# A change to a kernel

A Trainium2 kernel in Tile. Each change is traced through the code before it is run; then its result is given, and at the end why.

## The inputs

From the reference program:

~~~python
D_MODEL = 2048
BATCH = 1
SEQ = 512
DEPTH = 1
CTX_LEN = 256
GRID_W = 64
MIX_WIDTH = D_MODEL
MLSTM_HEAD_DIM = 128
MLSTM_HEADS = (MIX_WIDTH // 2) // MLSTM_HEAD_DIM
MLSTM_WIDTH = MLSTM_HEADS * MLSTM_HEAD_DIM
MLSTM_CHUNK = 128
DIFF_V_DIM = 128
DIFF_QK_DIM = DIFF_V_DIM // 2
DIFF_HEADS = (MIX_WIDTH - MLSTM_WIDTH) // DIFF_V_DIM
DIFF_WIDTH = DIFF_HEADS * DIFF_V_DIM
ROPE_FREQS = DIFF_QK_DIM // 4
ROPE_BASE = 10000.0
Q_BLOCK = 128
D_FF = 5632
CONV_W = 3
N_MOD = 6
EPS = 1e-6
OFF_MQ = 0
OFF_MK = MLSTM_WIDTH
OFF_MV = 2 * MLSTM_WIDTH
OFF_MO = 3 * MLSTM_WIDTH
OFF_MG = 4 * MLSTM_WIDTH
OFF_DQ = OFF_MG + 4 * MLSTM_HEADS
OFF_DK = OFF_DQ + DIFF_HEADS * 2 * DIFF_QK_DIM
OFF_DV = OFF_DK + DIFF_HEADS * 2 * DIFF_QK_DIM
IN_COLS = OFF_DV + DIFF_WIDTH
kernel_name = "hybrid_mlstm_diffattn_convffn_dit_block"
~~~

The reference program's inputs, by name, type and shape:

~~~text
x: float32 [1, 512, 2048]
c: float32 [1, 2048]
ctx: float32 [1, 256, 2048]
c_ctx: float32 [2048]
w_mod: float32 [1, 2048, 12288]
b_mod: float32 [1, 12288]
g_pre_mix: float32 [1, 2048]
g_post_mix: float32 [1, 2048]
w_in: float32 [1, 2048, 7200]
b_gate: float32 [1, 4, 8]
conv_qk_w: float32 [1, 3, 2048]
conv_qk_b: float32 [1, 2048]
g_mlstm: float32 [1, 1024]
lambda_q1: float32 [1, 64]
lambda_k1: float32 [1, 64]
lambda_q2: float32 [1, 64]
lambda_k2: float32 [1, 64]
g_diff: float32 [1, 128]
w_out: float32 [1, 2048, 2048]
g_pre_ffn: float32 [1, 2048]
g_post_ffn: float32 [1, 2048]
w_up: float32 [1, 2048, 11264]
conv_ffn_w: float32 [1, 3, 11264]
conv_ffn_b: float32 [1, 11264]
w_down: float32 [1, 5632, 2048]
~~~

## The kernel

This version passes the check below. Parts that the changes do not touch are left out, as marked.

~~~python
from contextlib import ExitStack
import concourse.bass as bass
import concourse.tile as tile
from concourse import mybir
F32 = mybir.dt.float32
F32R = mybir.dt.float32r
AF = mybir.ActivationFunctionType
ALU = mybir.AluOpType
AX = mybir.AxisListType
PSUM = bass.MemoryType.PSUM
DRAM = bass.MemoryType.DRAM
P = 128
D = 2048
KT = 16
TL = 512
TC = 256
TA = TL + TC
NH = 8
DFF = 5632
NFF = DFF // P
EPS = 1e-6
LAM_INIT = 0.8 - 0.6
QS = 64 ** -0.5
KS = 128 ** -0.5
MQ, MK, MV, MO, DQ, DK, DV = 0, 8, 16, 24, 32, 40, 48
MG = 56
# ... lines 27 to 33 stand in the diff
    for n, w in layout:
        out[n] = (off, off + w)
# ... lines 36 to 42 stand in the diff
    ("ident", 128), ("mf", 128), ("mb", 128), ("ones", 128), ("sel", 2),
])
class Prog:
    def __init__(self, tc, I, out):
# ... lines 47 to 66 stand in the diff
    def mm3(self, ps, whi, wlo, ahi, alo, start, stop):
        mm = self.nc.tensor.matmul
        mm(ps, whi, ahi, start=start, stop=False)
        mm(ps, whi, alo, start=False, stop=False)
        mm(ps, wlo, ahi, start=False, stop=stop)
    def setup(self, ctx):
# ... lines 73 to 80 stand in the diff
        self.ps_mm = e(tc.tile_pool(name="ps_mm", bufs=2, space=PSUM))
        self.ps_cx = e(tc.tile_pool(name="ps_cx", bufs=1, space=PSUM))
        self.ps_big = e(tc.tile_pool(name="ps_big", bufs=1, space=PSUM))
        self.ps_sm = e(tc.tile_pool(name="ps_sm", bufs=3, space=PSUM))
        self.dram = e(tc.tile_pool(name="scr", bufs=1, space=DRAM))
        self.cols = self.p_c.tile([P, NCOLS], F32, name="cols")
        self.tabs = self.p_c.tile([P, NTABS], F32, name="tabs")
        nc.sync.dma_start(self.cols, I["cols"])
        nc.sync.dma_start(self.tabs, I["tabs"])
        self.ident = self.T("ident")
        self.ones = self.T("ones")
        self.mhalf = self.p_c.tile([P, 8], F32, name="mhalf")
        nc.vector.memset(self.mhalf, -0.5)
    def C(self, n):
        a, b = COLS[n]
        return self.cols[:, a:b]
    def T(self, n):
        a, b = TABS[n]
        return self.tabs[:, a:b]
    def rstd(self, dst, ss, n, scale):
        nc = self.nc
        nc.vector.tensor_scalar(dst, ss, scale, EPS, ALU.mult, ALU.add)
# ... lines 103 to 114 stand in the diff
        pss = self.ps_sm.tile([P, 512], F32, tag="sm", name=name + "_ss")
        for j in range(n):
# ... lines 117 to 142 stand in the diff
        nc.tensor.matmul(pc[:, 2:4], res[:, 128:256], self.T("sel"), start=True, stop=True)
        a = self.C("bA")
        nc.vector.tensor_scalar(self.modc[:, kt, 0:2], pc[:, 0:2], a[:, 2 * kt:2 * kt + 1], None, ALU.add)
        nc.vector.tensor_scalar(self.modc[:, kt, 2:4], pc[:, 2:4], self.bA1[:, kt:kt + 1],
                                self.C("gpm")[:, kt:kt + 1], ALU.add, ALU.mult)
    def modulate_in(self, kt, which, x, rb, w, hi, lo):
        nc = self.nc
        s = self.modc[:, kt, 2 + which:3 + which]
        sh = self.modc[:, kt, which:which + 1]
        nc.vector.tensor_tensor(x, x, rb[:, :w], ALU.mult)
        nc.scalar.activation(hi, x, AF.Identity, bias=sh, scale=s)
        nc.vector.tensor_scalar(x, x, s, sh, ALU.mult, ALU.add)
        nc.vector.tensor_tensor(lo, x, hi.bitcast(F32), ALU.subtract)
    def modb_steps(self):
        nc, I = self.nc, self.I
        for q in range(4):
            for cc in range(4):
                acc = self.slot("macc")
                for kg in range(4):
                    raw = self.p_raw.tile([P, 2048], F32, tag="raw", name="raw")
                    nc.sync.dma_start(raw, I["wmB"][q, cc, kg])
                    for j in range(4):
                        kc = kg * 4 + j
                        c = self.csil[:, kc, 0:1]
                        r = raw[:, j * 512:(j + 1) * 512]
                        if kc == 0:
# ... lines 169 to 206 stand in the diff
        nc.vector.memset(self.csil, 0.0)
        nc.vector.scalar_tensor_tensor(th, th, 1.0, c2, ALU.add, ALU.mult)
        nc.vector.tensor_scalar(self.csil[:, :, 0:2], th, 0.5, None, ALU.mult)
        nc.vector.tensor_scalar(self.bA1, self.C("bA").rearrange("p (k j) -> p k j", j=2)[:, :, 1], 1.0, None, ALU.add)
        lam = self.C("lam").rearrange("p (a b) -> p a b", b=64)
        lt = self.p_s.tile([P, 2, 64], F32, tag="lt", name="lt")
        l2 = self.p_s.tile([P, 2], F32, tag="l2", name="l2")
        nc.vector.tensor_tensor(lt, lam[:, 0::2, :], lam[:, 1::2, :], ALU.mult)
        nc.vector.reduce_sum(l2, lt, axis=AX.X)
# ... lines 216 to 251 stand in the diff
            nc.sync.dma_start(t.rearrange("p (k t) -> p k t", k=2), I["cT"][k // 2])
            cxs += [t[:, :TC], t[:, TC:]]
        rbc = self.rms_bcast(cxs, TC, "rc")
        self.chl = []
        for kt in range(KT):
# ... lines 257 to 298 stand in the diff
        pa = self.p_at1
        self.cos = self.slot("cos")
        self.sin = self.slot("sin")
        nc.gpsimd.dma_start(self.cos, self.I["rope"][0])
        nc.gpsimd.dma_start(self.sin, self.I["rope"][1])
        self.cw = pa.tile([P, 16, 4], F32, name="cw")
        c = self.C("cqk").rearrange("p (a b) -> p a b", b=4)
        nc.vector.tensor_scalar(self.cw[:, 0:8, :], c[:, 0:8, :], 0.5, None, ALU.mult)
        nc.vector.tensor_scalar(self.cw[:, 8:16, :], c[:, 8:16, :], 0.5 * KS, None, ALU.mult)
        self.gml = pa.tile([P, 8], F32, name="gml")
        nc.vector.tensor_scalar(self.gml, self.C("gml"), 0.5, None, ALU.mult)
        self.gdf = pa.tile([P, 1], F32, name="gdf")
        nc.vector.tensor_scalar(self.gdf, self.C("gdf"), 1.0 - LAM_INIT, None, ALU.mult)
    def gates(self, psl, psc):
        nc = self.nc
        R = 40
        bg = self.C("bg")
        pg = self.p_s
        if True:
            def g(name):
                return self.p_a3.tile([R, TA], F32, tag="a3", name=name)
# ... lines 320 to 348 left out
            ml = pg.tile([R, 6], F32, name="g_ml")
# ... lines 350 to 377 left out
                ps = self.ps_sm.tile([P, 512], F32, tag="sm", name="gt")
# ... lines 379 to 393 left out
        nc.scalar.activation(dst, src, AF.Identity, bias=w[:, 3:4], scale=w[:, 1:2])
        nc.vector.scalar_tensor_tensor(dst[:, 1:n], src[:, 0:n - 1], w[:, 0:1], dst[:, 1:n], ALU.mult, ALU.add)
        nc.vector.scalar_tensor_tensor(dst[:, 0:n - 1], src[:, 1:n], w[:, 2:3], dst[:, 0:n - 1], ALU.mult, ALU.add)
    def mlstm_qko(self, h):
        nc = self.nc
        q = self.slot("q")
        self.conv3(q, self.acc.pop(MQ + h), self.cw[:, h, :], TL)
        th = self.slot("qth")
        nc.scalar.activation(th, q, AF.Tanh)
        nc.vector.scalar_tensor_tensor(q, th, 1.0, q, ALU.add, ALU.mult)
        self.q = q
        to = self.acc.pop(MO + h)
        nc.scalar.activation(to, to, AF.Tanh, scale=0.5)
        nc.vector.tensor_scalar(to, to, 1.0, self.gml[:, h:h + 1], ALU.add, ALU.mult)
        self.to = to
        self.mrow, self.wrow = [], []
        for d in range(2):
            for i, lst in ((0, self.mrow), (1, self.wrow)):
                t = self.slot("row")
                nc.gpsimd.dma_start(t, self.row_d[i, d, h:h + 1, :].broadcast_to([P, TL]))
                lst.append(t)
    def mlstm_k(self, h, psl, psc):
        nc = self.nc
        k = self.p_a3.tile([P, 774], F32, tag="a3", name="k")
        th = self.p_a3.tile([P, 774], F32, tag="a3", name="kth")
        w = self.cw[:, 8 + h, :]
        self.conv3(k[:, 0:TC], psc, w, TC)
        self.conv3(k[:, TC:TA], psl, w, TL)
        nc.scalar.activation(th[:, :TA], k[:, :TA], AF.Tanh, scale=1.0 / KS)
        nc.vector.scalar_tensor_tensor(k[:, :TA], th[:, :TA], 1.0, k[:, :TA], ALU.add, ALU.mult)
        self.k = k
        ps = self.ps_big.tile([P, 1024], F32, tag="big", name="kt")
        for j in range(6):
            nc.tensor.transpose(ps[:, j * P:(j + 1) * P], k[:, j * P:(j + 1) * P], self.ident)
        self.kw = []
        for d in range(2):
            t = self.p_a3.tile([P, 774], F32, tag="a3", name="kw")
            r = 32 * d + h
            tv = t[:, :TA].rearrange("p (c d) -> p c d", d=P)
            pv = ps[:, :TA].rearrange("p (c d) -> p c d", d=P)
            for (a, b, s) in (((0, 5, 0),) if d == 0 else ((0, 2, 4), (3, 6, 1))):
                nc.vector.tensor_tensor(tv[:, a:b, :], pv[:, a:b, :],
                                        self.wscol[:, s:s + b - a, r:r + 1].broadcast_to([P, b - a, P]), ALU.mult)
            self.kw.append(tv)
    def v_nat(self, psl, psc, w):
        nc = self.nc
        vt = self.p_a3.tile([P, 774], F32, tag="a3", name="vt")
        nc.scalar.copy(vt[:, 0:TC], psc)
        nc.scalar.copy(vt[:, TC:TA], psl)
        ps = self.ps_big.tile([P, 1024], F32, tag="big", name="vtp")
        for j in range(6):
            nc.tensor.transpose(ps[:, j * P:(j + 1) * P], vt[:, j * P:(j + 1) * P], self.ident)
        v = self.p_a3.tile([P, 6, 129], F32, tag="a3", name="v")
# ... lines 447 to 450 left out
    def mlstm_v(self, h, psl, psc):
        self.v = self.v_nat(psl, psc, 129)
    def mlstm_rest(self, h):
        nc = self.nc
        q, k, v = self.q, self.k, self.v
        C = []
        for d in range(2):
            kw = self.kw[d]
            c = self.p_cst.tile([P, 4, 129], F32, tag="cst", name="cst")
            order = (2, 3, 4, 5) if d == 0 else (5, 4, 3, 2)
            ps = self.ps_sm.tile([P, 512], F32, tag="sm", name="st")
# ... lines 462 to 464 left out
            for i in range(3):
                blk = order[i]
                col = blk if d == 0 else blk - 2
                ps = self.ps_sm.tile([P, 512], F32, tag="sm", name="st")
                nc.tensor.matmul(ps[:, :129], kw[:, blk, :], v[:, blk, :], start=True, stop=True)
                nc.vector.scalar_tensor_tensor(c[:, i + 1, :], c[:, i, :], self.dec[:, d, h, col:col + 1],
                                               ps[:, :129], ALU.mult, ALU.add)
            C.append(c)
        pss = self.ps_sm.tile([P, 512], F32, tag="sm", name="s")
        for j in range(4):
            nc.tensor.matmul(pss[:, j * P:(j + 1) * P], k[:, TC + j * P:TC + (j + 1) * P], q[:, j * P:(j + 1) * P],
                             start=True, stop=True)
        pw, qw = [], []
        for d in range(2):
            w = self.mrow[d]
            m = self.T("mf") if d == 0 else self.T("mb")
            for j in range(4):
                col = 2 + j if d == 0 else j
                nc.vector.scalar_tensor_tensor(w[:, j * P:(j + 1) * P], self.mrow[d][:, j * P:(j + 1) * P],
                                               self.acol[:, col, 32 * d + h:32 * d + h + 1], m,
                                               ALU.subtract, ALU.max)
            nc.scalar.activation(w, w, AF.Exp, scale=-1.0)
            nc.vector.tensor_tensor(w, pss, w, ALU.mult)
            pw.append(w)
            t = self.wrow[d]
# ... lines 490 to 496 stand in the diff
            js = slice(j * P, (j + 1) * P)
            for d in range(2):
                o = po[:, d * 129:(d + 1) * 129]
                st = j if d == 0 else 3 - j
                nc.tensor.matmul(o, pw[d][:, js], v[:, 2 + j, :], start=True, stop=False)
                nc.tensor.matmul(o, qw[d][:, js], C[d][:, st, :], start=False, stop=True)
            den = self.p_s.tile([P, 2], F32, tag="den", name="den")
            fl = self.p_s.tile([P, 2], F32, tag="fl", name="fl")
            nc.vector.tensor_copy(fl[:, 0:1], self.flcol[:, 2 + j, h:h + 1])
            nc.vector.tensor_copy(fl[:, 1:2], self.flcol[:, j, 32 + h:33 + h])
            pd = po[:, 128:387:129]
            pd = po[:, :258].rearrange("p (a b) -> p a b", b=129)[:, :, 128]
            nc.vector.scalar_tensor_tensor(den, pd, -1.0, fl, ALU.mult, ALU.max)
            nc.vector.tensor_tensor(den, pd, den, ALU.max)
# ... lines 511 to 517 stand in the diff
        pt = self.ps_sm.tile([P, 512], F32, tag="sm", name="ht")
        for j in range(4):
            nc.tensor.transpose(pt[:, j * P:(j + 1) * P], hn[:, j * P:(j + 1) * P], self.ident)
        nc.vector.tensor_tensor(self.to, pt, self.to, ALU.mult)
        self.put_mix(h, self.to)
    def rope(self, dst, src):
        nc = self.nc
        t = self.slot("rot")
        nc.vector.stream_shuffle(t, src, [i ^ 16 for i in range(32)])
        nc.vector.tensor_tensor(t, t, self.sin, ALU.mult)
        nc.vector.tensor_tensor(dst, src, self.cos, ALU.mult)
        nc.vector.tensor_tensor(dst, dst, t, ALU.add)
    def diff_q(self, h):
        a = self.acc.pop(DQ + h)
        self.rope(a, a)
        self.dq = a
    def diff_k(self, h, psl, psc):
        nc = self.nc
        k = self.p_a3.tile([P, 774], F32, tag="a3", name="dk")
        nc.scalar.copy(k[:, 0:TC], psc)
        nc.scalar.copy(k[:, TC:TA], psl)
        self.rope(k[:, TC:TA], k[:, TC:TA])
        self.dk = k
    def diff_v(self, h, psl, psc):
        self.dv = self.v_nat(psl, psc, P)
    def diff_rest(self, h):
# ... lines 544 to 550 stand in the diff
            pr = []
            z = self.p_s.tile([P, 2], F32, tag="z", name="z")
            mx = self.p_s.tile([P, 2], F32, tag="mx", name="mx")
            for c in range(2):
                cs = slice(64 * c, 64 * c + 64)
                ps = self.ps_big.tile([P, 1024], F32, tag="big", name="sc")
                nc.tensor.matmul(ps[:, 0:512], q[cs, ts], k[cs, 0:512], start=True, stop=True)
                nc.tensor.matmul(ps[:, 512:TA], q[cs, ts], k[cs, 512:TA], start=True, stop=True)
                nc.vector.reduce_max(mx[:, c:c + 1], ps[:, :TA], axis=AX.X)
                nc.vector.tensor_scalar(mx[:, c:c + 1], mx[:, c:c + 1], -QS, None, ALU.mult)
                p = self.p_a3.tile([P, 774], F32, tag="a3", name="p")
                nc.scalar.activation(p[:, :TA], ps[:, :TA], AF.Exp, bias=mx[:, c:c + 1], scale=QS, accum_out=z[:, c:c + 1])
                pr.append(p)
            rz = self.p_s.tile([P, 2], F32, tag="rz", name="rz")
            cf = self.p_s.tile([P, 1], F32, tag="cf", name="cf")
            nc.vector.reciprocal(rz, z)
            nc.vector.scalar_tensor_tensor(cf, rz[:, 1:2], z[:, 0:1], self.nlam, ALU.mult, ALU.mult)
            nc.vector.scalar_tensor_tensor(pr[0][:, :TA], pr[1][:, :TA], cf, pr[0][:, :TA], ALU.mult, ALU.add)
            pt = self.ps_big.tile([P, 1024], F32, tag="big", name="pt")
            for j in range(6):
                nc.tensor.transpose(pt[:, j * P:(j + 1) * P], pr[0][:, j * P:(j + 1) * P], self.ident)
            pT = self.p_a3.tile([P, 774], F32, tag="a3", name="pT")
            nc.scalar.copy(pT[:, :TA], pt[:, :TA])
            po = self.ps_sm.tile([P, 512], F32, tag="sm", name="do")
# ... lines 575 to 581 stand in the diff
        pt = self.ps_sm.tile([P, 512], F32, tag="sm", name="ot")
        for j in range(4):
            nc.tensor.transpose(pt[:, j * P:(j + 1) * P], on[:, j * P:(j + 1) * P], self.ident)
        m = self.slot("mixd")
        nc.scalar.activation(m, pt, AF.Copy, scale=self.gdf)
        self.put_mix(8 + h, m)
    def put_mix(self, k, t):
        if k % 8 < 6:
# ... lines 590 to 693 stand in the diff
                nc.scalar.activation(u, u, AF.Silu)
                v = self.up(2 * f + 1)
                nc.vector.tensor_tensor(u, u, v, ALU.mult)
# ... lines 697 to 722 stand in the diff
    import numpy as np
    import concourse.bacc as bacc
    from concourse.bass_utils import run_bass_kernel_spmd
    f32 = np.float32
    A = {k: np.asarray(v) for k, v in inputs.items()}
    con = np.ascontiguousarray
    def colt(v):
        return v.reshape(-1, P).T
    arrays = {}
    x, cx = A["x"][0], A["ctx"][0]
    arrays["xT"] = con(x.T.reshape(KT, P, TL))
    arrays["xn"] = con(x.reshape(4, P, D))
    arrays["cT"] = con(cx.T.reshape(KT // 2, 2, P, TC).transpose(0, 2, 1, 3))
    wm = A["w_mod"][0].reshape(KT, P, 6, KT, P)
    arrays["wmA"] = con(wm[:, :, 0:2].transpose(3, 1, 0, 2, 4)).reshape(KT, P, KT * 256)
    wb = A["w_mod"][0].reshape(4, 4, P, 6, 4, 512)[:, :, :, 2:6]
    arrays["wmB"] = con(wb.transpose(3, 4, 0, 2, 1, 5)).reshape(4, 4, 4, P, 2048)
    wi = A["w_in"][0]
    g0 = 4 * 1024
    wmain = np.concatenate([wi[:, :g0], wi[:, g0 + 32:]], axis=1)
    wt = wmain.reshape(KT, P, 56, P).transpose(2, 1, 0, 3)
    wg = np.zeros((D, P), f32)
    for i, r in enumerate((0, 64, 32, 96)):
        wg[:, r:r + 8] = wi[:, g0 + 8 * i:g0 + 8 * i + 8]
# ... lines 747 to 768 stand in the diff
    put("bg", bg)
    cq = np.concatenate([A["conv_qk_w"][0], A["conv_qk_b"][0][None]], axis=0)
    put("cqk", cq.reshape(4, 16, P).transpose(2, 1, 0))
    put("gml", colt(A["g_mlstm"][0]))
    put("gdf", A["g_diff"][0])
    cf = np.concatenate([A["conv_ffn_w"][0], A["conv_ffn_b"][0][None]], axis=0)
    put("cff", cf.reshape(4, 2, NFF, P).transpose(3, 2, 1, 0))
    lam = np.concatenate([A["lambda_q1"][0], A["lambda_k1"][0], A["lambda_q2"][0], A["lambda_k2"][0]])
    put("lam", np.broadcast_to(lam, (P, 256)))
    arrays["cols"] = cols
    tabs = np.zeros((P, NTABS), f32)
    i = np.arange(P)
    tv = {
        "ident": np.eye(P), "ones": np.ones((P, P)),
        "mf": np.where(i[:, None] <= i[None, :], 0.0, 1e30),
        "mb": np.where(i[:, None] >= i[None, :], 0.0, 1e30),
        "sel": (i[:, None] % 32 == np.arange(2)[None, :]),
# ... lines 786 to 797 left out
    I = {}
    arrays = {f"in_{k}": v for k, v in arrays.items()}
    for k, v in arrays.items():
        I[k[3:]] = nc.dram_tensor(k, v.shape, mybir.dt.from_np(v.dtype), kind="ExternalInput").ap()
# ... lines 802 to 806 left out
~~~

## The check

Each version is built for the chip and then run in the instruction-level simulator with its race detector on. The run must end, and the outputs must be finite and agree with the reference within bounds. A version can fail by a data race, a semaphore race, a deadlock, NaN or inf, wrong values, a read of memory that it has not written, or a refusal by the build. The simulator fills memory that was never written with NaN and refuses most reads of bytes that still belong to an earlier tile. Tile gives a tile its slot at its first write; tiles of one tag take their slots in the order in which the code first writes them, while other ready work may be reordered; a deadlock over slots is found when the kernel is built. The race detector takes semaphore waits and drains, with what follows from them, as order. Queue order serves between TensorE's matmuls and transposes, except in the row-tile case below; on another engine it does not order a compute instruction's write after an earlier compute instruction's read, whatever the distance. It also counts as data races, when nothing orders them, two engines on one PSUM bank and 32-partition quadrant, reads included; two matmuls from different row tiles of one tiling mode into one bank and quadrant; and two Pool instructions in which different Q7 cores both read or both write the same 16 partitions, the cores being counted from each operand's start partition. A wait on an engine's compute instruction covers its earlier compute instructions. Most reads of SBUF or PSUM bytes last written under another tensor's name are refused, padding included.

## Change 1, to the kernel above

~~~diff
--- before.py
+++ after.py
@@ -27,7 +27,7 @@
 FIRST = [MQ, MQ + 1, MQ + 2, MQ + 3, MO, MO + 1, MO + 2, MO + 3, DQ, DQ + 1, DQ + 2, DQ + 3]
 KB = 2
 NKB = KT // KB
-CONST_COLS = {}
+MIXG = [[0, 1, 2, 3], [8, 9, 10, 11], [4, 5, 12, 13], [6, 7, 14, 15]]
 def _cols(layout):
     off = 0
     out = {}
@@ -36,7 +36,7 @@
         off += w
     return out, off
 COLS, NCOLS = _cols([
-    ("c2", 32), ("bA", 32), ("bBc", 32), ("gpm", 16), ("gpf", 16),
+    ("c2", 32), ("bA", 32), ("gpm", 16),
     ("bg", 1), ("cqk", 64), ("gml", 8), ("gdf", 1), ("cff", 88 * 4), ("lam", 256),
 ])
 TABS, NTABS = _cols([
@@ -47,20 +47,27 @@
         self.tc, self.nc, self.I, self.out = tc, tc.nc, I, out
     def slot(self, name, dt=F32):
         return self.p_slot.tile([P, 512], dt, tag="slot", name=name)
-    def load_w(self, src, n):
+    def load_w(self, src, n, act=False):
         raw = self.p_raw.tile([P, 2048], F32, tag="raw", name="raw")
         self.nc.sync.dma_start(raw[:, :n], src)
         his, los = [], []
-        for j in range(0, n, 512):
-            hi = self.p_w.tile([P, 512], F32R, tag="whi", name="whi")
-            lo = self.p_w.tile([P, 512], F32R, tag="wlo", name="wlo")
-            self.split(hi, lo, raw[:, j:j + 512])
+        if act:
+            bh, bl = self.act("wact"), self.act("wact")
+        for j in range(n // 512):
+            if act:
+                hi, lo = bh[:, j, :], bl[:, j, :]
+            else:
+                hi = self.p_w.tile([P, 512], F32R, tag="whi", name="whi")
+                lo = self.p_w.tile([P, 512], F32R, tag="wlo", name="wlo")
+            self.split(hi, lo, raw[:, j * 512:(j + 1) * 512])
             his.append(hi)
             los.append(lo)
         def get(o, w):
             p, q = o // 512, o % 512
             return his[p][:, q:q + w], los[p][:, q:q + w]
         return get
+    def act(self, name):
+        return self.p_act.tile([P, 4, 512], F32R, tag="act", name=name)
     def split(self, hi, lo, src):
         self.nc.scalar.copy(hi, src)
         self.nc.vector.tensor_tensor(lo, src, hi.bitcast(F32), ALU.subtract)
@@ -73,8 +80,8 @@
         nc, tc, I = self.nc, self.tc, self.I
         e = ctx.enter_context
         self.p_c = e(tc.tile_pool(name="const", bufs=1))
-        self.p_slot = e(tc.tile_pool(name="slots", bufs=36))
-        self.p_act = e(tc.tile_pool(name="acts", bufs=32))
+        self.p_slot = e(tc.tile_pool(name="slots", bufs=30))
+        self.p_act = e(tc.tile_pool(name="acts", bufs=8))
         self.p_raw = e(tc.tile_pool(name="raw", bufs=2))
         self.p_w = e(tc.tile_pool(name="w", bufs=4))
         self.p_s = e(tc.tile_pool(name="small", bufs=2))
@@ -103,12 +110,14 @@
         nc.gpsimd.tensor_tensor(dst, dst, self.mhalf[:, :n], ALU.pow)
     def rms_bcast(self, xs, w, name):
         nc = self.nc
-        acc = self.slot(name + "_acc")
+        def tmp(n):
+            return self.p_st.tile([P, 512], F32, tag=n, name=name + n, bufs=2 if n in ("rsq", "rrb") else 1)
+        acc = tmp("racc")
         for k in range(KT):
             if k == 0:
                 nc.scalar.activation(acc[:, :w], xs[0], AF.Square)
             else:
-                sq = self.slot(name + "_sq")
+                sq = tmp("rsq")
                 nc.scalar.activation(sq[:, :w], xs[k], AF.Square)
                 nc.vector.tensor_tensor(acc[:, :w], acc[:, :w], sq[:, :w], ALU.add)
         n = w // P
@@ -117,26 +126,26 @@
             nc.tensor.matmul(pss[:, j:j + 1], acc[:, j * P:(j + 1) * P], self.ones[:, 0:1], start=True, stop=True)
         r = self.p_s.tile([P, 4], F32, tag="r4", name=name + "_r")
         self.rstd(r[:, :n], pss[:, :n], n, 1.0 / D)
-        dg = self.slot(name + "_dg")
+        dg = tmp("rdg")
         for j in range(n):
             nc.vector.tensor_scalar(dg[:, j * P:(j + 1) * P], self.ident, r[:, j:j + 1], None, ALU.mult)
         psb = self.ps_sm.tile([P, 512], F32, tag="sm", name=name + "_b")
         nc.tensor.matmul(psb[:, :w], self.ones, dg[:, :w], start=True, stop=True)
-        rb = self.slot(name + "_rb")
+        rb = tmp("rrb")
         nc.scalar.copy(rb[:, :w], psb[:, :w])
         return rb
     def mod_a(self, kt):
         nc, I = self.nc, self.I
         ps = self.ps_big.tile([P, 1024], F32, tag="big", name="mod")
         for half in range(2):
-            raw = self.p_raw.tile([P, 2048], F32, tag="raw", name="raw")
+            raw = self.p_mr.tile([P, 2048], F32, tag="mraw", name="mraw")
             nc.sync.dma_start(raw, I["wmA"][kt, :, half * 2048:(half + 1) * 2048])
             for j in range(8):
                 kc = half * 8 + j
                 q = kc % 4
                 nc.tensor.matmul(ps[32 * q:32 * q + 32, :256], self.csil[:, kc, :], raw[:, j * 256:(j + 1) * 256],
                                  start=kc < 4, stop=kc >= 12, skip_group_check=True, tile_position=(0, 32 * q))
-        res = self.slot("mod_res")
+        res = self.p_st.tile([P, 256], F32, tag="mres", name="mres")
         nc.scalar.copy(res[:, :256], ps[:, :256])
         pc = self.ps_cx.tile([P, 512], F32, tag="cx", name="modc")
         nc.tensor.matmul(pc[:, 0:2], res[:, 0:128], self.T("sel"), start=True, stop=True)
@@ -169,38 +178,28 @@
                             nc.vector.tensor_scalar(acc, r, c, None, ALU.mult)
                         else:
                             nc.vector.scalar_tensor_tensor(acc, r, c, acc, ALU.mult, ALU.add)
-                    yield
-                pc = self.ps_cx.tile([P, 512], F32, tag="cx", name="modc2")
-                ks = slice(cc * 4, cc * 4 + 4)
-                if q in (1, 2):
-                    for j in range(4):
-                        nc.tensor.matmul(pc[:, j:j + 1], acc[:, j * P:(j + 1) * P], self.ones[:, 0:1], start=True, stop=True)
-                    b = self.C("bBc")[:, (q - 1) * 16 + cc * 4:(q - 1) * 16 + cc * 4 + 4]
-                    if q == 1:
-                        nc.vector.tensor_tensor(self.sh2[:, ks], pc[:, :4], b, ALU.add)
-                    else:
-                        nc.vector.tensor_tensor(self.s2[:, ks], pc[:, :4], b, ALU.add)
-                        nc.vector.scalar_tensor_tensor(self.s2[:, ks], self.s2[:, ks], 1.0, self.C("gpf")[:, ks], ALU.add, ALU.mult)
-                else:
-                    g = 0 if q == 0 else 1
-                    cs = slice(cc * 512, (cc + 1) * 512)
-                    rb, rg = self.slot("rb"), self.slot("rg")
-                    nc.gpsimd.dma_start(rb[0:1, :], I["rows"][g:g + 1, cs])
-                    nc.gpsimd.dma_start(rg[0:1, :], I["rows"][2 + g:3 + g, cs])
-                    nc.tensor.matmul(pc[0:1, :], self.ones[:, 0:1], acc, start=True, stop=True)
-                    nc.vector.tensor_tensor(rb[0:1, :], pc[0:1, :], rb[0:1, :], ALU.add)
-                    nc.vector.tensor_tensor(rb[0:1, :], rb[0:1, :], rg[0:1, :], ALU.mult)
-                    nc.gpsimd.dma_start(self.gg_d[g:g + 1, cs], rb[0:1, :])
+                    if kg < 3:
+                        yield
+                pc = self.ps_sm.tile([P, 512], F32, tag="sm", name="modr")
+                cs = slice(cc * 512, (cc + 1) * 512)
+                rb = self.slot("rb")
+                nc.gpsimd.dma_start(rb[0:1, :], I["rows"][q:q + 1, cs])
+                nc.tensor.matmul(pc[0:1, :], self.ones[:, 0:1], acc, start=True, stop=True)
+                nc.vector.tensor_tensor(rb[0:1, :], pc[0:1, :], rb[0:1, :], ALU.add)
+                if q != 1:
+                    rg = self.slot("rg")
+                    nc.gpsimd.dma_start(rg[0:1, :], I["rows"][4 + q:5 + q, cs])
+                    nc.vector.scalar_tensor_tensor(rb[0:1, :], rb[0:1, :], 1.0 if q == 2 else 0.0, rg[0:1, :], ALU.add, ALU.mult)
+                nc.gpsimd.dma_start(self.gg_d[q:q + 1, cs], rb[0:1, :])
+                yield
     def phase_in(self):
         nc, I = self.nc, self.I
         pc = self.p_c
         self.modc = pc.tile([P, KT, 4], F32, name="modc_sb")
         self.bA1 = pc.tile([P, KT], F32, name="bA1")
         self.csil = pc.tile([P, KT, 32], F32, name="csil")
-        self.sh2 = pc.tile([P, KT], F32, name="sh2")
-        self.s2 = pc.tile([P, KT], F32, name="s2")
         self.nlam = pc.tile([P, 1], F32, name="nlam")
-        self.gg_d = self.dram.tile([2, D], F32, name="gg_d")
+        self.gg_d = self.dram.tile([4, D], F32, name="gg_d")
         c2 = self.C("c2").rearrange("p (k j) -> p k j", j=2)
         th = self.p_s.tile([P, KT, 2], F32, tag="cth", name="cth")
         nc.scalar.activation(th, c2, AF.Tanh, scale=0.5)
@@ -216,36 +215,93 @@
         nc.scalar.activation(l2, l2, AF.Exp)
         nc.vector.tensor_tensor(self.nlam, l2[:, 1:2], l2[:, 0:1], ALU.subtract)
         nc.vector.tensor_scalar(self.nlam, self.nlam, -LAM_INIT, None, ALU.add)
+        self.steps = self.modb_steps()
+        self.nstep = 0
+        self.mix = [None] * KT
+        self.mix_d = self.dram.tile([KT, P, TL], F32, name="mix_d")
+        self.acc_d = self.dram.tile([48, P, TL], F32, name="acc_d")
+        self.acc = {}
+        with self.tc.tile_pool(name="start", bufs=2) as self.p_st, \
+                self.tc.tile_pool(name="mraw", bufs=3) as self.p_mr:
+            self.startup()
+            for base in (MQ, MO, DQ):
+                self.lat_tile(base + 4)
+            self.spill([b + h for h in (1, 2, 3, 4) for b in (MQ, MO, DQ)])
+            self.context()
+        with self.tc.tile_pool(name="at1", bufs=1) as self.p_at1, \
+                self.tc.tile_pool(name="cst", bufs=2) as self.p_cst, \
+                self.tc.tile_pool(name="a3", bufs=11) as self.p_a3:
+            self.attn_setup()
+            psl, psc = self.proj(MG, True)
+            self.gates(psl, psc)
+            for h in range(NH):
+                for base in (MQ, MO, DQ):
+                    if h >= 5:
+                        self.lat_tile(base + h)
+                    elif h >= 1:
+                        t = self.slot("accr")
+                        nc.gpsimd.dma_start(t, self.acc_d[base + h])
+                        self.acc[base + h] = t
+                self.mlstm_qko(h)
+                if h % 2 == 0:
+                    self.step(48)
+                self.mlstm_k(h, *self.proj(MK + h, True))
+                self.mlstm_v(h, *self.proj(MV + h, True))
+                self.mlstm_rest(h)
+                self.diff_q(h)
+                self.diff_k(h, *self.proj(DK + h, True))
+                self.diff_v(h, *self.proj(DV + h, True))
+                self.diff_rest(h)
+    def step(self, limit):
+        if self.nstep < limit:
+            self.nstep += 1
+            next(self.steps, None)
+    def lat_tile(self, m):
+        ps, _ = self.proj(m, False)
+        self.acc[m] = self.slot("acc")
+        self.nc.scalar.copy(self.acc[m], ps)
+    def spill(self, ms):
+        for m in ms:
+            self.nc.gpsimd.dma_start(self.acc_d[m], self.acc.pop(m))
+    def startup(self):
+        nc, I = self.nc, self.I
         xs = []
         for k in range(KT):
             t = self.slot("xT")
             nc.sync.dma_start(t, I["xT"][k])
             xs.append(t)
         rb = self.rms_bcast(xs, TL, "rx")
-        self.lhi, self.llo = [], []
-        acc = {}
+        self.ah = [self.act("lhi") for _ in range(4)]
+        self.al = [self.act("llo") for _ in range(4)]
+        def prep(kt):
+            self.mod_a(kt)
+            hi, lo = self.hl(kt)
+            self.modulate_in(kt, 0, xs[kt], rb, TL, hi, lo)
+        for kt in range(KB):
+            prep(kt)
+        n = 0
         for kb in range(NKB):
-            for kt in range(kb * KB, (kb + 1) * KB):
-                self.mod_a(kt)
-                hi = self.p_act.tile([P, 512], F32R, tag="act", name="lhi")
-                lo = self.p_act.tile([P, 512], F32R, tag="act", name="llo")
-                self.modulate_in(kt, 0, xs[kt], rb, TL, hi, lo)
-                self.lhi.append(hi)
-                self.llo.append(lo)
             for half in range(2):
                 get = self.load_w(I["w0"][kb, half], 1536)
+                if kb + 1 < NKB:
+                    for kt in range((kb + 1) * KB + half * KB // 2, (kb + 1) * KB + (half + 1) * KB // 2):
+                        prep(kt)
                 for j in range(6):
                     m = FIRST[half * 6 + j]
-                    ps = self.ps_mm.tile([P, 512], F32, tag="mm", name="mm")
+                    n += 1
+                    if n % 5 < 2:
+                        ps = self.ps_mm.tile([P, 512], F32, tag="mm", name="mm0")
+                    else:
+                        ps = self.ps_sm.tile([P, 512], F32, tag="sm", name="mm0")
                     for k2 in range(KB):
-                        kt = kb * KB + k2
-                        self.mm3(ps, *get((j * KB + k2) * P, P), self.lhi[kt], self.llo[kt], k2 == 0, k2 == KB - 1)
+                        self.mm3(ps, *get((j * KB + k2) * P, P), *self.hl(kb * KB + k2), k2 == 0, k2 == KB - 1)
                     if kb == 0:
-                        acc[m] = self.slot("acc")
-                        nc.scalar.copy(acc[m], ps)
+                        self.acc[m] = self.slot("acc")
+                        nc.scalar.copy(self.acc[m], ps)
                     else:
-                        nc.vector.tensor_tensor(acc[m], ps, acc[m], ALU.add)
-        self.acc = acc
+                        nc.vector.tensor_tensor(self.acc[m], ps, self.acc[m], ALU.add)
+    def context(self):
+        nc, I = self.nc, self.I
         cxs = []
         for k in range(0, KT, 2):
             t = self.slot("cT")
@@ -257,42 +313,22 @@
             t = self.slot("chl", F32R)
             self.modulate_in(kt, 1, cxs[kt], rbc, TC, t[:, :TC], t[:, TC:])
             self.chl.append(t)
-        self.steps = self.modb_steps()
-        self.mix = [None] * KT
-        self.mix_d = self.dram.tile([KT, P, TL], F32, name="mix_d")
-        self.attn_setup()
-        psl, psc = self.proj(MG, True)
-        self.gates(psl, psc)
-        for h in range(NH):
-            if h >= 4:
-                for base in (MQ, MO, DQ):
-                    psl, _ = self.proj(base + h, False)
-                    acc[base + h] = self.slot("acc")
-                    nc.scalar.copy(acc[base + h], psl)
-            self.mlstm_qko(h)
-            self.mlstm_k(h, *self.proj(MK + h, True))
-            self.mlstm_v(h, *self.proj(MV + h, True))
-            self.mlstm_rest(h)
-            self.diff_q(h)
-            self.diff_k(h, *self.proj(DK + h, True))
-            self.diff_v(h, *self.proj(DV + h, True))
-            self.diff_rest(h)
-        for _ in self.steps:
-            pass
+    def hl(self, kt):
+        return self.ah[kt // 4][:, kt % 4, :], self.al[kt // 4][:, kt % 4, :]
     def proj(self, m, with_ctx):
         get = self.load_w(self.I["w1"][m], 2048)
         psl = self.ps_mm.tile([P, 512], F32, tag="mm", name="mm")
-        for kt in range(KT):
-            self.mm3(psl, *get(kt * P, P), self.lhi[kt], self.llo[kt], kt == 0, kt == KT - 1)
         psc = None
         if with_ctx:
-            psc = self.ps_cx.tile([P, 512], F32, tag="cx", name="cx")
-            for kt in range(KT):
-                c = self.chl[kt]
-                self.mm3(psc[:, :TC], *get(kt * P, P), c[:, :TC], c[:, TC:], kt == 0, kt == KT - 1)
-            psc = psc[:, :TC]
-        for _ in range(2):
-            next(self.steps, None)
+            psc = self.ps_cx.tile([P, 512], F32, tag="cx", name="cx")[:, :TC]
+        for g in range(4):
+            for kt in range(4 * g, 4 * g + 4):
+                self.mm3(psl, *get(kt * P, P), *self.hl(kt), kt == 0, kt == KT - 1)
+            if with_ctx:
+                for kt in range(4 * g, 4 * g + 4):
+                    c = self.chl[kt]
+                    self.mm3(psc, *get(kt * P, P), c[:, :TC], c[:, TC:], kt == 0, kt == KT - 1)
+        self.step(48)
         return psl, psc
     def attn_setup(self):
         nc = self.nc
@@ -490,7 +526,6 @@
             nc.gpsimd.tensor_tensor(t, q, t, ALU.mult)
             qw.append(t)
         hn = self.slot("hn")
-        sq = self.slot("hsq")
         ss = self.p_s.tile([P, 4], F32, tag="hss", name="hss")
         for j in range(4):
             po = self.ps_sm.tile([P, 512], F32, tag="sm", name="o")
@@ -511,7 +546,7 @@
             nc.vector.reciprocal(den, den)
             nc.scalar.activation(hn[:, js], po[:, 0:P], AF.Copy, scale=den[:, 0:1])
             nc.vector.scalar_tensor_tensor(hn[:, js], po[:, 129:257], den[:, 1:2], hn[:, js], ALU.mult, ALU.add)
-            nc.scalar.activation(sq[:, js], hn[:, js], AF.Square, accum_out=ss[:, j:j + 1])
+            nc.scalar.activation(self.junk(), hn[:, js], AF.Square, accum_out=ss[:, j:j + 1])
         self.rstd(ss, ss, 4, 1.0 / P)
         h3 = hn.rearrange("p (a b) -> p a b", b=P)
         nc.vector.tensor_tensor(h3, h3, ss.unsqueeze(2).broadcast_to([P, 4, P]), ALU.mult)
@@ -544,7 +579,6 @@
         nc = self.nc
         q, k, v = self.dq, self.dk, self.dv
         on = self.slot("on")
-        sq = self.slot("osq")
         ss = self.p_s.tile([P, 4], F32, tag="oss", name="oss")
         for t in range(4):
             ts = slice(t * P, (t + 1) * P)
@@ -575,7 +609,7 @@
             for j in range(6):
                 nc.tensor.matmul(po[:, :P], pT[:, j * P:(j + 1) * P], v[:, j, 0:P], start=j == 0, stop=j == 5)
             nc.scalar.activation(on[:, ts], po[:, :P], AF.Copy, scale=rz[:, 0:1])
-            nc.scalar.activation(sq[:, ts], on[:, ts], AF.Square, accum_out=ss[:, t:t + 1])
+            nc.scalar.activation(self.junk(), on[:, ts], AF.Square, accum_out=ss[:, t:t + 1])
         self.rstd(ss, ss, 4, 1.0 / P)
         o3 = on.rearrange("p (a b) -> p a b", b=P)
         nc.vector.tensor_tensor(o3, o3, ss.unsqueeze(2).broadcast_to([P, 4, P]), ALU.mult)
@@ -590,104 +624,134 @@
             self.nc.gpsimd.dma_start(self.mix_d[k], t)
         else:
             self.mix[k] = t
+    def junk(self):
+        return self.p_s.tile([P, P], F32, tag="junk", name="junk")
     def get_mix(self, k):
         if self.mix[k] is None:
             self.mix[k] = self.slot("mixr")
             self.nc.gpsimd.dma_start(self.mix[k], self.mix_d[k])
         return self.mix[k]
-    def nat_group(self, wsrc, acts, y, first):
-        nc = self.nc
+    def nat_unit(self, get, acts, tt, y, cc, first, pool, tag):
+        nc = self.nc
+        ts = slice(tt * P, (tt + 1) * P)
+        ps = pool.tile([P, 512], F32, tag=tag, name="nat")
+        for j in range(4):
+            self.mm3b(ps, acts[0][j][:, ts], acts[1][j][:, ts], *get(j * 512, 512), j == 0, j == 3)
+        if first:
+            y[tt][cc] = self.slot("y")
+            nc.scalar.copy(y[tt][cc], ps)
+        else:
+            nc.vector.tensor_tensor(y[tt][cc], ps, y[tt][cc], ALU.add)
+    def nat_group(self, wsrc, acts, y, first, pool, tag):
         for cc in range(4):
             get = self.load_w(wsrc(cc), 2048)
             for tt in range(4):
-                ts = slice(tt * P, (tt + 1) * P)
-                ps = self.ps_sm.tile([P, 512], F32, tag="sm", name="nat")
-                for j, (hi, lo) in enumerate(acts):
-                    self.mm3b(ps, hi[:, ts], lo[:, ts], *get(j * 512, 512), j == 0, j == 3)
-                if first:
-                    y[tt][cc] = self.slot("y")
-                    nc.scalar.copy(y[tt][cc], ps)
-                else:
-                    nc.vector.tensor_tensor(y[tt][cc], ps, y[tt][cc], ALU.add)
+                self.nat_unit(get, acts, tt, y, cc, first, pool, tag)
+    def nat_last(self, wsrc, acts, y, pool, tag, n_act, each, post):
+        gets = [self.load_w(wsrc(cc), 2048, act=cc < n_act) for cc in range(4)]
+        for tt in range(4):
+            for cc in range(4):
+                self.nat_unit(gets[cc], acts, tt, y, cc, False, pool, tag)
+                each(tt, cc)
+            post(tt)
     def mm3b(self, ps, ahi, alo, whi, wlo, start, stop):
         mm = self.nc.tensor.matmul
         mm(ps, ahi, whi, start=start, stop=False)
         mm(ps, ahi, wlo, start=False, stop=False)
         mm(ps, alo, whi, start=False, stop=stop)
-    def row_stats(self, tiles, name):
-        nc = self.nc
-        ss = self.p_s.tile([P, 4], F32, tag="rs4", name=name)
-        r = self.p_s.tile([P, 1], F32, tag="rs1", name=name + "r")
-        for cc in range(4):
-            sq = self.slot("rsq")
-            nc.scalar.activation(sq, tiles[cc], AF.Square, accum_out=ss[:, cc:cc + 1])
-        nc.vector.reduce_sum(r, ss, axis=AX.X)
+    def stat(self, ss, cc, t):
+        self.nc.scalar.activation(self.junk5(), t, AF.Square, accum_out=ss[:, cc:cc + 1])
+    def junk5(self):
+        return self.p_x.tile([P, 512], F32, tag="junk5", name="junk5", bufs=2)
+    def stat_done(self, ss):
+        r = self.p_s.tile([P, 1], F32, tag="rs1", name="rs1")
+        self.nc.vector.reduce_sum(r, ss, axis=AX.X)
         self.rstd(r, r, 1, 1.0 / D)
         return r
-    def load_gg(self, g):
+    def load_row(self, g):
         out = []
         for cc in range(4):
-            t = self.slot("gg")
+            t = self.p_x.tile([P, 512], F32, tag="row", name="row", bufs=12)
             self.nc.sync.dma_start(t, self.gg_d[g:g + 1, cc * 512:(cc + 1) * 512].broadcast_to([P, 512]))
             out.append(t)
         return out
+    def new_ss(self):
+        return self.p_s.tile([P, 4], F32, tag="ss4", name="ss4", bufs=4)
     def phase_out(self):
         nc, I = self.nc, self.I
-        self.y = [[None] * 4 for _ in range(4)]
-        mh, ml = [], []
-        for k in range(KT):
-            hi = self.p_act.tile([P, 512], F32R, tag="act", name="mhi")
-            lo = self.p_act.tile([P, 512], F32R, tag="act", name="mlo")
-            self.split(hi, lo, self.get_mix(k))
-            mh.append(hi)
-            ml.append(lo)
-        for g in range(4):
-            self.nat_group(lambda cc: I["wo"][cc, g], [(mh[4 * g + j], ml[4 * g + j]) for j in range(4)], self.y, g == 0)
-        gg = self.load_gg(0)
-        self.hhi = [self.p_act.tile([P, 512], F32R, tag="act", name="hhi") for _ in range(KT)]
-        self.hlo = [self.p_act.tile([P, 512], F32R, tag="act", name="hlo") for _ in range(KT)]
+        self.y = y = [[None] * 4 for _ in range(4)]
         self.x1_d = self.dram.tile([4, P, D], F32, name="x1_d")
-        for tt in range(4):
-            ts = slice(tt * P, (tt + 1) * P)
-            r = self.row_stats(self.y[tt], "r1")
-            x1 = []
+        rows = {}
+        ssy = [self.new_ss() for _ in range(4)]
+        def each(tt, cc):
+            self.stat(ssy[tt], cc, y[tt][cc])
+            nc.vector.tensor_tensor(y[tt][cc], y[tt][cc], rows[0][cc], ALU.mult)
+        def post(tt):
+            r = self.stat_done(ssy[tt])
+            ss = self.p_s.tile([P, 4], F32, tag="ssx", name="ssx")
+            xs = []
             for cc in range(4):
                 xn = self.slot("xn")
                 cs = slice(cc * 512, (cc + 1) * 512)
                 nc.sync.dma_start(xn, I["xn"][tt, :, cs])
-                y = self.y[tt][cc]
-                nc.vector.scalar_tensor_tensor(y, y, r, gg[cc], ALU.mult, ALU.mult)
-                nc.vector.tensor_tensor(xn, xn, y, ALU.add)
-                nc.sync.dma_start(self.x1_d[tt, :, cs], xn)
-                x1.append(xn)
-            r2 = self.row_stats(x1, "r2")
+                nc.vector.scalar_tensor_tensor(xn, y[tt][cc], r, xn, ALU.mult, ALU.add)
+                self.stat(ss, cc, xn)
+                nc.gpsimd.dma_start(self.x1_d[tt, :, cs], xn)
+                xs.append(xn)
+            r2 = self.stat_done(ss)
             for cc in range(4):
-                nc.vector.tensor_scalar(x1[cc], x1[cc], r2, None, ALU.mult)
+                nc.vector.scalar_tensor_tensor(y[tt][cc], xs[cc], r2, rows[2][cc], ALU.mult, ALU.mult)
+                nc.vector.tensor_tensor(y[tt][cc], y[tt][cc], rows[1][cc], ALU.add)
+        for g in range(4):
+            hi, lo = self.act("mhi"), self.act("mlo")
+            for j, k in enumerate(MIXG[g]):
+                self.split(hi[:, j, :], lo[:, j, :], self.get_mix(k))
+            acts = ([hi[:, j, :] for j in range(4)], [lo[:, j, :] for j in range(4)])
+            if g < 3:
+                self.nat_group(lambda cc: I["wo"][cc, g], acts, y, g == 0, self.ps_mm, "mm")
+            else:
+                for q in (0, 1, 2):
+                    rows[q] = self.load_row(q)
+                self.nat_last(lambda cc: I["wo"][cc, g], acts, y, self.ps_mm, "mm", 3, each, post)
+        self.ah = [self.act("hhi") for _ in range(4)]
+        self.al = [self.act("hlo") for _ in range(4)]
+        for tt in range(4):
+            ts = slice(tt * P, (tt + 1) * P)
+            for cc in range(4):
                 pt = self.ps_sm.tile([P, 512], F32, tag="sm", name="xt")
                 for j in range(4):
-                    nc.tensor.transpose(pt[:, j * P:(j + 1) * P], x1[cc][:, j * P:(j + 1) * P], self.ident)
-                hf = self.slot("hf")
-                for j in range(4):
-                    k = cc * 4 + j
-                    js = slice(j * P, (j + 1) * P)
-                    s, sh = self.s2[:, k:k + 1], self.sh2[:, k:k + 1]
-                    nc.scalar.activation(self.hhi[k][:, ts], pt[:, js], AF.Identity, bias=sh, scale=s)
-                    nc.vector.tensor_scalar(hf[:, js], pt[:, js], s, sh, ALU.mult, ALU.add)
-                    nc.vector.tensor_tensor(self.hlo[k][:, ts], hf[:, js], self.hhi[k][:, ts].bitcast(F32), ALU.subtract)
+                    nc.tensor.transpose(pt[:, j * P:(j + 1) * P], y[tt][cc][:, j * P:(j + 1) * P], self.ident)
+                pt = pt.rearrange("p (a b) -> p a b", b=P)
+                self.split(self.ah[cc][:, :, ts], self.al[cc][:, :, ts], pt)
     def up(self, m):
         get = self.load_w(self.I["wu"][m], 2048)
         ps = self.ps_mm.tile([P, 512], F32, tag="mm", name="mm")
         for kt in range(KT):
-            self.mm3(ps, *get(kt * P, P), self.hhi[kt], self.hlo[kt], kt == 0, kt == KT - 1)
-        u = self.slot("u")
+            self.mm3(ps, *get(kt * P, P), *self.hl(kt), kt == 0, kt == KT - 1)
+        u = self.p_x.tile([P, 512], F32, tag="u", name="u", bufs=4)
         c = self.C("cff").rearrange("p (a b) -> p a b", b=4)
         self.conv3(u, ps, c[:, m, :], TL)
+        self.step(64)
         return u
     def phase_ffn(self):
         nc, I = self.nc, self.I
-        self.y = [[None] * 4 for _ in range(4)]
-        for g in range(NFF // 4):
-            acts = []
+        self.y = y = [[None] * 4 for _ in range(4)]
+        rows = []
+        ssy = [self.new_ss() for _ in range(4)]
+        def each(tt, cc):
+            self.stat(ssy[tt], cc, y[tt][cc])
+            nc.vector.tensor_tensor(y[tt][cc], y[tt][cc], rows[cc], ALU.mult)
+        def post(tt):
+            r = self.stat_done(ssy[tt])
+            for cc in range(4):
+                x1 = self.slot("x1")
+                cs = slice(cc * 512, (cc + 1) * 512)
+                nc.sync.dma_start(x1, self.x1_d[tt, :, cs])
+                nc.vector.scalar_tensor_tensor(x1, y[tt][cc], r, x1, ALU.mult, ALU.add)
+                nc.sync.dma_start(self.out[tt, :, cs], x1)
+        NG = NFF // 4
+        for g in range(NG):
+            acts = ([], [])
             for j in range(4):
                 f = g * 4 + j
                 u = self.up(2 * f)
@@ -697,26 +761,18 @@
                 hi = self.slot("fhi", F32R)
                 lo = self.slot("flo", F32R)
                 self.split(hi, lo, u)
-                acts.append((hi, lo))
-            self.nat_group(lambda cc: I["wd"][g, cc], acts, self.y, g == 0)
-        gg = self.load_gg(1)
-        for tt in range(4):
-            r = self.row_stats(self.y[tt], "r3")
-            for cc in range(4):
-                x1 = self.slot("x1")
-                cs = slice(cc * 512, (cc + 1) * 512)
-                nc.sync.dma_start(x1, self.x1_d[tt, :, cs])
-                y = self.y[tt][cc]
-                nc.vector.scalar_tensor_tensor(y, y, r, gg[cc], ALU.mult, ALU.mult)
-                nc.vector.tensor_tensor(x1, x1, y, ALU.add)
-                nc.sync.dma_start(self.out[tt, :, cs], x1)
+                acts[0].append(hi)
+                acts[1].append(lo)
+            if g == NG - 1:
+                rows += self.load_row(3)
+                self.nat_last(lambda cc: I["wd"][g, cc], acts, y, self.ps_sm, "sm", 4, each, post)
+            else:
+                self.nat_group(lambda cc: I["wd"][g, cc], acts, y, g == 0, self.ps_sm, "sm")
     def build(self):
         with ExitStack() as ctx:
             self.setup(ctx)
-            with self.tc.tile_pool(name="at1", bufs=1) as self.p_at1, \
-                    self.tc.tile_pool(name="cst", bufs=2) as self.p_cst, \
-                    self.tc.tile_pool(name="a3", bufs=7) as self.p_a3:
-                self.phase_in()
+            self.phase_in()
+            self.p_x = ctx.enter_context(self.tc.tile_pool(name="ext", bufs=2))
             self.phase_out()
             self.phase_ffn()
 def kernel(**inputs):
@@ -747,22 +803,21 @@
     arrays["w1"] = con(np.concatenate([wt, wg.reshape(KT, P, 1, P).transpose(2, 1, 0, 3)], axis=0)).reshape(57, P, 2048)
     w0 = wt[np.array(FIRST)].reshape(2, 6, P, NKB, KB, P)
     arrays["w0"] = con(w0.transpose(3, 0, 2, 1, 4, 5)).reshape(NKB, 2, P, 6 * KB * P)
-    arrays["wo"] = con(A["w_out"][0].reshape(4, 4, P, 4, 512).transpose(3, 0, 2, 1, 4)).reshape(4, 4, P, 2048)
+    wo = A["w_out"][0].reshape(KT, P, 4, 512)[np.array(MIXG)]
+    arrays["wo"] = con(wo.transpose(3, 0, 2, 1, 4)).reshape(4, 4, P, 2048)
     wu = A["w_up"][0].reshape(KT, P, 2, NFF, P)
     arrays["wu"] = con(wu.transpose(3, 2, 1, 0, 4)).reshape(2 * NFF, P, 2048)
     wd = A["w_down"][0].reshape(NFF // 4, 4, P, 4, 512)
     arrays["wd"] = con(wd.transpose(0, 3, 2, 1, 4)).reshape(NFF // 4, 4, P, 2048)
     bm = A["b_mod"][0].reshape(6, D)
-    arrays["rows"] = con(np.stack([bm[2], bm[5], A["g_post_mix"][0], A["g_post_ffn"][0]]))
+    arrays["rows"] = con(np.stack([bm[2], bm[3], bm[4], bm[5], A["g_post_mix"][0], bm[3], A["g_pre_ffn"][0], A["g_post_ffn"][0]]))
     cols = np.zeros((P, NCOLS), f32)
     def put(n, v):
         a, b = COLS[n]
         cols[:, a:b] = v.reshape(P, b - a)
     put("c2", np.stack([colt(A["c"][0]), colt(A["c_ctx"])], axis=2))
     put("bA", np.stack([colt(bm[0]), colt(bm[1])], axis=2))
-    put("bBc", np.concatenate([colt(bm[3]), colt(bm[4])], axis=1))
     put("gpm", colt(A["g_pre_mix"][0]))
-    put("gpf", colt(A["g_pre_ffn"][0]))
     bg = np.zeros((P,), f32)
     for i, r in enumerate((0, 64, 32, 96)):
         bg[r:r + 8] = A["b_gate"][0][i]
~~~

### Trace

1. Hunks in order.
- `MIXG` replaces `CONST_COLS`; `COLS` loses `bBc`, `gpf`.
- `load_w` gains `act`; `act()` gives [P,4,512] F32R tiles.
- Pools: slots 36→30, acts 32×2 KiB→8×8 KiB.
- `rms_bcast` and `mod_a` scratch move to `p_st`, `p_mr`.
- `modb_steps` writes four `gg_d` rows, through an `sm` bank.
- `phase_in` splits into startup, spill, context and heads; adds `acc_d`, `step`, `hl`; `proj` interleaves two groups.
- `hsq`/`osq` become `junk`.
- `phase_out` and `phase_ffn` gain `nat_unit`, `nat_last`, row tables and pool `p_x`.
- Host: `wo` permuted, `rows` has eight rows.

2. Does the modulation algebra hold? `rows` is bm2, bm3, bm4, bm5, g_post_mix, bm3, g_pre_ffn, g_post_ffn. q=0 gives (acc+bm2)·rows[4]; q=1 skips the product; q=2 adds 1.0 and takes rows[6]; q=3 takes rows[7]. In `post`, `xs*r2*rows[2] + rows[1]` is (1+scale)·g·x + shift, as `s2`/`sh2` gave. `each` takes the square before multiplying by `rows[0]`, so the statistic is of the unscaled y. Values agree.

3. Are rows 0..2 written before `load_row`? Each (q,cc) yields three times inside kg plus once at the end: four `next` calls finish a cc, 48 finish q=0..2. Calls of `step(48)`: 3 `lat_tile` in startup, 1 for MG, 4 projections × 8 heads = 32, 3×3 for h=5..7 = 9, plus h=0,2,4,6 = 4. Total 49, capped at 48. The 48th falls in the DK projection of h=7, and it issues the last `gg_d` write before its yield. In the FFN 88 `up` calls supply the remaining 16, before `load_row(3)` at g=10. Closed.

4. Slots (30), counted live in program order.
- Startup: 16 `xT` + 12 `acc` = 28, and scratch no longer uses slots.
- After it: 12 acc + macc + 3 acc = 16; `spill` pops 12.
- Context: 3 acc + macc + 8 cT + 16 chl = 28.
- Heads: 16 chl + cos + sin = 18, leaving 12. At h=7 mix[6] and mix[14] stay resident, leaving 10. Held in `mlstm_rest`: q, to, dq, four rows, hn = 8, plus macc (steps 45 onward) = 9. It fits with one spare.
- Does a step that takes rb and rg fall there? Step 40 is the V projection of h=6: 7 held, macc, rb, rg = 10 of 12. Step 48 comes after q and the rows are dead. Closed.
- phase_out: y 16 + up to 4 mix + xn at most 8 = 28. FFN: y 16 + 8 hi/lo + macc, rb, rg = 27.

5. Act slots (8). Startup: ah, al = 8, dead after the last `proj`. In `phase_out` g=3: mhi, mlo plus `n_act`=3 pairs = 8; cc=3 takes 4 of 4 whi and wlo. hhi/hlo are first written only after every `post`, when those eight are dead. Last FFN group: `n_act`=4 is 8 tiles, first written after its last `up`, the last reader of ah/al. No cycle of waits appears. Raw has two slots, each released by its split.

6. Are all act bytes written before read? `prep(0)` and `prep(1)` precede kb=0. At kb, half 0 prepares 2(kb+1) and half 1 the next one, so kb=7 finds 14 and 15 ready. `hl(kt)` uses kt//4 and kt%4. After phase_out, `ah[cc][:, :, ts]` over four tt fills all four blocks, block j being feature tile 4cc+j. Names match readers.

7. Spill: pops MQ, MO, DQ at h=1..4; `FIRST` made h=0..3, `lat_tile(base+4)` made h=4. Reload covers 1≤h<5, recompute h≥5, h=0 stays. Highest index 32+7 < 48. These are tile accesses of one DRAM tile, tracked like `mix_d`, so the reload waits for the spill's completion, which the Trainium skill's DMA page requires for a DMA that reads another's bytes.

8. PSUM: mm 2 + cx 1 + big 2 + sm 3 = 8 banks, unchanged. `proj` holds psl and psc open together; do their first matmuls clear each other's bits? The Trainium skill's PSUM page confines the clear to the bank written; mm and cx are different banks. `modr` takes an sm bank at a step, where no other sm tile is waiting on it. Startup alternates mm and sm: 1/4-style rotation with prompt evacuation.

9. Operands. `split` with `pt` as [P,4,128]: scalar copy PSUM→SBUF, then vector subtract with one PSUM and one SBUF input; legal. `scalar_tensor_tensor` on `rb[0:1]` and `rg[0:1]` both start at partition 0. The q=2 `rows` broadcast is a source with repeats, which is allowed. GpSimd gains only DMA issues.

10. `wo`: reshape (16,P,4,512), indexed by `MIXG` to (4,4,P,4,512), transposed to (cc,g,P,j,512). `phase_out` splits mix `MIXG[g][j]` into block j. `put_mix` spills k%8<6, so 6,7,14,15 stay resident, exactly group 3. Closed.

11. Space, bytes per partition against about 208 KiB. Common: slots 61440 + acts 65536 + raw 16384 + w 16384 = 159744. Const: 3072+2080+32+256+64+2048+32 = 7584. Visible small tags, padded to 32 bytes: about 3264. Sum 170592.
- Startup adds p_st 12288+2048 and mraw 24576: 209504.
- Heads add a3 11×3104 = 34144 and cst 4160: 208896, leaving about 3900 for at1. Seen there: cw 256, gml 32, gdf 32; wscol, acol, flcol and dec by their indices about 960+960+960+320. About 3520, fitting narrowly. The true allocations and any further small tags are in left-out lines. Compared with the passing version the head phase grows by about 960 bytes (slots −12288, a3 +12416, junk and ss +1152, constants −320).
- Out phase: p_x 24576+4096+8192 gives 207456.
Fits on the printed lines; not certain.

12. Junk tiles: two buffers, written by ScalarE, never read; Tile orders reuse. `ss` columns are all four written before `reduce_sum`. `ssx` and `rs1` rotate two deep with r dead before the next tt. Rows: 12 buffers for 12 tiles, then four reused after `phase_out` ends.

13. Weighing: no certain fault. Riskiest new access is the `row_d`-to-`hn` slot peak at h=7, closed by 18+2+9 = 29 ≤ 30; the residual doubt is the space sum in the head phase. The forecast is a pass.

Verdict before the run: it passes the check (chance of passing: 77 in 100).

### Result

The version passed the check.

## Why change 1 passed

A near version produced NaN or inf:

~~~text
NonfiniteError: gg_d_97 has 65536 nan elements, 100%
~~~

From that version to this one:

~~~diff
--- before.py
+++ after.py
@@ -179,5 +179,6 @@
                         else:
                             nc.vector.scalar_tensor_tensor(acc, r, c, acc, ALU.mult, ALU.add)
-                    yield
+                    if kg < 3:
+                        yield
                 pc = self.ps_sm.tile([P, 512], F32, tag="sm", name="modr")
                 cs = slice(cc * 512, (cc + 1) * 512)
@@ -191,4 +192,5 @@
                     nc.vector.scalar_tensor_tensor(rb[0:1, :], rb[0:1, :], 1.0 if q == 2 else 0.0, rg[0:1, :], ALU.add, ALU.mult)
                 nc.gpsimd.dma_start(self.gg_d[q:q + 1, cs], rb[0:1, :])
+                yield
     def phase_in(self):
         nc, I = self.nc, self.I
~~~

The tightest new point is the step budget against the `gg_d` reads. The earlier kernel drained its generator with `for _ in self.steps: pass`; the new one stops at `self.step(48)`, so the 48th `next` must already have issued the last row 2 write. It does. Each (q, cc) yields after kg 0, 1 and 2 and again after `nc.gpsimd.dma_start(self.gg_d[q:q + 1, cs], rb[0:1, :])`: four calls per cc, 16 per q, 48 for q = 0, 1, 2. The code offers 49 calls, and the 48th is the DK projection of h = 7, before `load_row(2)`.

The near version yielded after kg 3 too and not after the write. Its 48th call stopped between the sums and the row write of q = 2, cc = 3; the write needed call 49, which the limit refuses until `up`, after `load_row(2)`. `gg_d[2:3, 1536:2048]` was therefore unwritten when broadcast to [P, 512]: 128 × 512 = 65536 elements, the message's number, all NaN. The message names no row; the code gives it. By the same count, row 3 would have lost its last quarter under `self.step(64)` (not run). The deciding rule comes from the code, together with the simulator's NaN fill of unwritten memory.

On a chip. No chip run of this version is shown, and a pass in the simulator leaves that open.

The trace in hindsight. The forecast was right. Step 3 decided it: 3 + 1 + 32 + 9 + 4 = 49 calls, the 48th in the DK projection of h = 7, the write before its yield. Recounting confirms this.

False: step 7, "Highest index 32+7": `acc_d` is used only for h = 1 to 4, so the highest is 32 + 4 = 36. Step 8, "1/4-style rotation": `n % 5 < 2` puts two of five on mm and three on sm. Step 4, "up to 4 mix": groups 0 to 2 of `phase_out` reload four tiles while 6, 7, 14 and 15 stay resident, eight in all; no `xn` is live then, so 16 + 8 = 24 still fits in 30. Step 5, "each released by its split": the raw tiles of `modb_steps` are never split; their last `scalar_tensor_tensor` releases them.

The sums of step 11 recount correctly, but the head-phase fit rested on left-out lines; the pass settles that doubt for the build. Step 13 ranked the slot peak above the step count, where the near version broke.

To carry over. When a drained generator becomes one advanced a fixed number of times, count the calls to the limit and check that the last allowed call passes the final write that a later phase reads, not merely the arithmetic before it.
